# A change to a kernel

A Trainium2 kernel in raw Bass. Each change is traced through the code before it is run; then its result is given, and at the end why.

## The inputs

From the reference program:

~~~python
D_MODEL = 1024
BATCH = 1
SEQ = 512
DEPTH = 2
DEC_BATCH = 8
DEC_SEQ = 1
PAST_LEN = 4096
PAGE_SIZE = 128
N_EVEN = (DEPTH + 1) // 2
N_ODD = DEPTH // 2
GLA_HEADS = 4
GLA_DK = D_MODEL // 16
GLA_DV = D_MODEL // 8
GLA_K_WIDTH = GLA_HEADS * GLA_DK
GLA_V_WIDTH = GLA_HEADS * GLA_DV
GATE_RANK = 16
GATE_NORMALIZER = 16.0
POOL_WINDOWS = (2, 4, 8, 16)
POOL_GROUPS = len(POOL_WINDOWS)
POOL_WIDTH = D_MODEL // 2
POOL_GROUP_WIDTH = POOL_WIDTH // POOL_GROUPS
POOL_BUF = max(POOL_WINDOWS) - 1
EVEN_IN = 2 * GLA_K_WIDTH + 2 * GLA_V_WIDTH + GATE_RANK + POOL_WIDTH
RET_HEADS = 4
RET_DK = D_MODEL // RET_HEADS
RET_DV = 2 * RET_DK
RET_QK_WIDTH = RET_HEADS * RET_DK
RET_V_WIDTH = RET_HEADS * RET_DV
ODD_IN = 2 * RET_QK_WIDTH + 2 * RET_V_WIDTH
ROPE_BASE = 10000.0
D_FF = -(-8 * D_MODEL // (3 * 256)) * 256
CHUNK = 64
EPS = 1e-6
kernel_name = "hybrid_gla_pool_retnet_step"
_drawn_inputs = setup_inputs
def setup_inputs(seed: int = 0) -> dict:
    key = jax.random.key(seed)
    ks = jax.random.split(key, 24)
    f32 = jnp.float32
    def nrm(k, shape, scale):
        return jax.random.normal(k, shape, f32) * scale
    return {
        "x_prompt": nrm(ks[0], (BATCH, SEQ, D_MODEL), 1.0),
        "x_sample": nrm(ks[1], (DEC_BATCH, DEC_SEQ, D_MODEL), 1.0),
        "state_gla": nrm(ks[2], (N_EVEN, DEC_BATCH, GLA_HEADS, GLA_DK, GLA_DV), 0.5),
        "state_pool": nrm(ks[3], (N_EVEN, DEC_BATCH, POOL_BUF, POOL_WIDTH), 1.0),
        "state_ret": nrm(ks[4], (N_ODD, DEC_BATCH, RET_HEADS, RET_DK, RET_DV), 1.0),
        "norm_mix": 1.0 + nrm(ks[5], (DEPTH, D_MODEL), 0.02),
        "norm_ffn": 1.0 + nrm(ks[6], (DEPTH, D_MODEL), 0.02),
        "norm_final": 1.0 + nrm(ks[7], (D_MODEL,), 0.02),
        "w_in_even": nrm(ks[8], (N_EVEN, D_MODEL, EVEN_IN), D_MODEL ** -0.5),
        "w_gate_b": nrm(ks[9], (N_EVEN, GATE_RANK, GLA_K_WIDTH), GATE_RANK ** -0.5),
        "b_gate": nrm(ks[10], (N_EVEN, GLA_K_WIDTH), 0.1),
        "gla_gain": 1.0 + nrm(ks[11], (N_EVEN, GLA_DV), 0.02),
        "pool_w": nrm(ks[12], (N_EVEN, POOL_GROUPS, POOL_GROUP_WIDTH, POOL_GROUP_WIDTH),
                       POOL_GROUP_WIDTH ** -0.5),
        "pool_scale": 1.0 + nrm(ks[13], (N_EVEN, POOL_WIDTH), 0.02),
        "w_out_even": nrm(ks[14], (N_EVEN, GLA_V_WIDTH + POOL_WIDTH, D_MODEL),
                          (GLA_V_WIDTH + POOL_WIDTH) ** -0.5),
        "w_in_odd": nrm(ks[15], (N_ODD, D_MODEL, ODD_IN), D_MODEL ** -0.5),
        "w_out_odd": nrm(ks[16], (N_ODD, RET_V_WIDTH, D_MODEL), RET_V_WIDTH ** -0.5),
        "w_ffn_gate": nrm(ks[17], (DEPTH, D_MODEL, D_FF), D_MODEL ** -0.5),
        "w_ffn_up": nrm(ks[18], (DEPTH, D_MODEL, D_FF), D_MODEL ** -0.5),
        "w_ffn_down": nrm(ks[19], (DEPTH, D_FF, D_MODEL), D_FF ** -0.5),
    }
def setup_inputs(seed=0):
    import zlib
    import numpy as np
    out = dict(_drawn_inputs(seed))
    spreads = {}
    factors = {'norm_ffn': 2.875, 'norm_final': 2.864, 'gla_gain': 5.311, 'pool_scale': 3.709}
    for name, (base, spread) in spreads.items():
        noise = np.random.default_rng([zlib.crc32(name.encode()), seed]).standard_normal(out[name].shape)
        drawn = base * np.exp(spread * noise) if base else spread * noise
        out[name] = __import__('jax').numpy.asarray(drawn.astype(out[name].dtype))
    for name, factor in factors.items():
        out[name] = (out[name] * factor).astype(out[name].dtype)
    return out
~~~

## The kernel

This version passes the check below. Parts that the changes do not touch are left out, as marked.

~~~python
from contextlib import ExitStack
import numpy as np
import concourse.bass as bass
from concourse import mybir
F32 = mybir.dt.float32
F32R = mybir.dt.float32r
ACT = mybir.ActivationFunctionType
ALU = mybir.AluOpType
ds = bass.ds
P = 128
DM, KT = 1024, 8
NP_, NS, T = 512, 8, 520
HT = T // 2
BLK = NP_ // P
FT = 22
CH = 64
NCH = NP_ // CH
W_FULL, W_DOWN = 2048, 11 * P
HEADS = 4
EPS = 1e-6
N_E, N_EO, N_F, N_D, N_OI, N_OO = 8, 4, FT, 16, 24, 8
# ... lines 22 to 25 left out
C_OI = C_D[0] + N_D
C_OO = C_OI + N_OI
# ... lines 28 to 33 left out
M_EO = len(E_ORDER)
M_F = [M_EO + 8, 0]
M_D = [M_F[0] + 2 * FT, 0]
M_OI = M_D[0] + 8
# ... lines 38 to 43 stand in the diff
    at = nc.alloc_sbuf_tensor_at
    cursor = [16544]
    def fixed(name, shape, dt):
        t = at(name, shape, dt, offset=cursor[0])
        cursor[0] += (int(np.prod(shape[1:])) * 4 + 31) // 32 * 32
        return t
    TB = T * 4
    raw = [fixed(f"raw{i}", [P, W_FULL], F32) for i in range(2)]
    whi = [fixed(f"whi{i}", [P, W_FULL], F32R) for i in range(2)]
    wlo = [fixed(f"wlo{i}", [P, W_FULL], F32R) for i in range(2)]
    x = fixed("x", [P, KT, T], F32)
    h = [fixed("h_hi", [P, KT, T], F32R), fixed("h_lo", [P, KT, T], F32R)]
# ... lines 56 to 63 stand in the diff
    rr = fixed("rr", [P, 20], F32)
    R, TOP = cursor[0], 229344
    def region(name, shape, dt, off):
        size = int(np.prod(shape[1:])) * 4
        assert R + off + size <= TOP, (name, R + off + size - TOP)
        return at(name, shape, dt, offset=R + off), off + size
# ... lines 70 to 75 left out
    states, _ = region("states", [P, 2, NCH, P], F32, o)
    ex, o = region("ex", [P, 2, T], F32, o3)
    kdtok, _ = region("kdtok", [P, BLK, 256], F32, o3)
# ... lines 79 to 81 left out
    gsil, _ = region("gsil", [P, 4, T], F32, o)
# ... lines 83 to 85 left out
    evs, _ = region("evs", [NS, 512], F32, o)
# ... lines 87 to 99 left out
    pout, o = region("pout", [P, 4, NS + 1, 15], F32, o)
    o32, oh = region("o32", [P, 16, T], F32, 0)
    o_lo, _ = region("o_lo", [P, 16, T], F32R, 0)
    o_hi, _ = region("o_hi", [P, 16, T], F32R, oh)
# ... lines 104 to 109 stand in the diff
    ktok, o = region("ktok", [P, BLK, 256], F32, o)
    rg, o = region("rg", [P, 4, T], F32, o)
# ... lines 112 to 119 stand in the diff
        ps = [ctx.enter_context(nc.psum_tensor(f"ps{i}", [P, 2, 512], F32)) for i in range(2)]
        ax = [ctx.enter_context(nc.psum_tensor(f"ax{i}", [P, 512], F32)) for i in range(4)]
        s_raw = [sem("raw0_loaded"), sem("raw1_loaded")]
        s_whi, s_wlo = sem("weights_hi"), sem("weights_lo")
        s_mm, s_out, s_half = sem("mtile_done"), sem("mtile_taken"), sem("half_mtile_done")
        s_x = [sem(f"x{i}_loaded") for i in range(4)]
        s_vec, s_ones, s_id, s_wa = sem("vec_loaded"), sem("ones_loaded"), sem("ident_loaded"), sem("wa_loaded")
        s_reset, s_wgb, s_gsl, s_poolw, s_pbuf, s_invc = [sem(n + "_loaded") for n in
                                                         ("reset", "wgb", "gs", "poolw", "pbuf", "invc")]
        s_eps = sem("eps_set")
        s_hhi, s_hlo = sem("h_hi_written"), sem("h_lo_written")
        s_sq, s_acc = sem("x_squared"), sem("squares_summed")
        s_ms, s_rt, s_rr, s_bc, s_rstd = (sem("mean_square"), sem("rms"), sem("rms_inverted"),
                                          sem("rstd_spread"), sem("rstd_written"))
        s_sg, s_hid, s_hidhi, s_hidlo = sem("silu_gate"), sem("hidden"), sem("hidden_hi"), sem("hidden_lo")
        s_wah, s_wal, s_z1, s_sp, s_la, s_b, s_eb, s_enb = [sem(n) for n in (
            "wa_hi_written", "wa_lo_written", "z_written", "softplus_step", "log_decay", "decay_summed",
            "decay_exp", "decay_exp_inv")]
        s_qe, s_ke, s_dl, s_edl, s_kd, s_gsd = [sem(n) for n in (
            "q_decayed", "k_decayed", "decay_to_end", "decay_to_end_exp", "k_decayed_to_end", "gla_dec_decayed")]
        s_vt, s_vtc, s_at, s_atc, s_am = [sem(n) for n in (
            "gla_v_turned", "gla_v_taken", "gla_att", "gla_att_taken", "gla_att_masked")]
        s_kt, s_ktc, s_vb, s_dn, s_u, s_st = [sem(n) for n in (
            "gla_kv_turned", "gla_kv_taken", "gla_v_spread", "gla_dec_state", "gla_chunk_kv", "gla_states")]
        s_o, s_oc, s_od, s_odc, s_osq = [sem(n) for n in (
            "gla_o", "gla_o_taken", "gla_dec_o", "gla_dec_o_taken", "gla_o_squared")]
        s_oms, s_ort, s_orr, s_obc, s_on = [sem(n) for n in (
            "gla_ms", "gla_rms", "gla_rms_inverted", "gla_rstd_spread", "gla_o_normed")]
        s_gs, s_og, s_ophi, s_oplo = sem("gla_silu"), sem("gla_gated"), sem("op_hi_written"), sem("op_lo_written")
        s_pl, s_pm, s_rows = sem("pool_step"), sem("pooled"), sem("pool_rows_written")
        s_es = sem("even_stores")
        r_cs, r_csr, r_d = sem("ret_tables_loaded"), sem("ret_tables_scaled"), sem("ret_decay_loaded")
        r_rp, r_rot, r_ks = sem("ret_rope_products"), sem("ret_rotated"), sem("ret_dec_k")
        r_tr, r_trc, r_sc, r_p = sem("ret_turned"), sem("ret_turned_taken"), sem("ret_scores"), sem("ret_probs")
        r_pv, r_pvc, r_st, r_stc, r_sto = [sem(n) for n in (
            "ret_pv", "ret_pv_taken", "ret_state", "ret_state_taken", "ret_state_stored")]
        r_in = [sem(f"ret_dec_in{i}") for i in range(4)]
# ... lines 157 to 162 stand in the diff
        s_ohi, s_olo = sem("o_hi_written"), sem("o_lo_written")
        s_y, s_yst = sem("y_written"), sem("y_stored")
        s_astep, s_pstep = sem("scalar_step"), sem("gpsimd_step")
        block = ctx.enter_context(nc.Block())
        def halves(t, i):
            return t[:, ds(i, 1), :].rearrange("p a (b n) -> p (a b) n", b=2)
        def flat(t, i):
            return t[:, ds(i, 1), :].rearrange("p a n -> p (a n)")
        def two(t):
# ... lines 172 to 174 left out
        def want(eng, s, v):
            if not isinstance(v, int) or v > 0:
                eng.wait_ge(s, v)
# ... lines 178 to 181 left out
        def _(sp):
            def load(c, slot, src, idx, n):
                if not isinstance(c, int) or c >= 2:
                    sp.wait_ge(s_whi, c - 1)
                    sp.wait_ge(s_wlo, c - 1)
                sp.dma_start(raw[slot][:, 0:n],
                             src[ds(idx, 1)].rearrange("a p n -> p (a n)")).then_inc(s_raw[slot], 16)
# ... lines 189 to 223 left out
        def _(act):
# ... lines 225 to 274 left out
            def pool_hi(q):
                act.wait_ge(s_mm, E_AT[f"p{q}"] + 1)
                act.activation(halves(op_hi, 4 + q), mt(E_AT[f"p{q}"]), ACT.Copy,
                               scale=vec[:, V_PS + q:V_PS + q + 1]).then_inc(s_ophi, 1)
# ... lines 279 to 308 left out
            for q in range(HEADS):
                act.wait_ge(s_og, q + 1)
                act.activation(op_hi[:, q, :], tmp[q][:], ACT.Copy).then_inc(s_ophi, 1)
# ... lines 312 to 315 left out
            def ffn(l):
                c0, m0, d0, dm = C_F[l], M_F[l], C_D[l], M_D[l]
                nrm = 1 + 2 * l
                def pair(i, size, first=False):
                    for j in range(2):
# ... lines 321 to 324 left out
                        act.wait_ge(s_out, m0 + 2 * n + 1)
                        want(act, s_hid, g)
                        act.activation(t1[:], t0[:], ACT.Silu).then_inc(s_sg, 1)
# ... lines 328 to 330 left out
                        act.activation(flat(hid_hi, n), t3[:], ACT.Copy).then_inc(s_hidhi, 1)
# ... lines 332 to 335 left out
                def down(m, size):
                    if size:
                        hi(d0 + 2 * m + 2, 0, size, (s_half, KT * l + m + 1))
                    if l == 0:
                        h_hi(2, m, (s_out, dm + m + 1))
                    if size:
                        hi(d0 + 2 * m + 3, 1, size, (s_mm, dm + m + 1))
                with act.Fori(0, KT - 1) as m:
# ... lines 344 to 363 stand in the diff
                def chunk(n):
                    hi(C_OI + 6 * hh + n + 2, n % 2, W_FULL, (s_mm, m0 + 2 * n + 2))
# ... lines 366 to 394 stand in the diff
                    settled()
                    for b in range(2):
# ... lines 397 to 404 stand in the diff
                    act.activation(o32[:, ds(4 * hh + q, 1), 0:NP_].rearrange("p a n -> p (a n)"), ax[q % 2][:],
                                   ACT.Copy).then_inc(r_pvc, 1)
                def state(q):
                    act.wait_ge(r_st, 2 * hh + q + 1)
                    act.activation(rst[:, q, :], ax[q][:], ACT.Copy).then_inc(r_stc, 1)
# ... lines 410 to 431 stand in the diff
                    h_hi(3, n, (s_out, M_OO + n + 1))
                    hi(C_OO + n + 2, j, W_FULL, (s_mm, M_OO + n + 1))
            ffn(1)
            root(4)
        @block.vector
        def _(dve):
            def lo(c, slot, size):
                dve.wait_ge(s_whi, c + 1)
                dve.tensor_tensor(wlo[slot][:, 0:size], raw[slot][:, 0:size], whi[slot][:, 0:size].bitcast(F32),
                                  ALU.subtract).then_inc(s_wlo, 1)
            def h_lo(n, m):
                dve.wait_ge(s_hhi, 8 * n + m + 1)
                dve.scalar_tensor_tensor(out=flat(h[1], m), in0=flat(x, m), scalar=gain(n, m),
                                         in1=flat(h[0], m).bitcast(F32), op0=ALU.mult,
                                         op1=ALU.subtract).then_inc(s_hlo, 1)
# ... lines 447 to 449 left out
            def taken(m, par, out, other=None, op=ALU.mult):
                dve.wait_ge(s_mm, m + 1)
                dve.tensor_tensor(out, ps[par][:, :, 0:HT], two(rstd) if other is None else other, op).then_inc(s_out, 1)
            dve.wait_ge(s_wah, 1)
            dve.tensor_tensor(wa_lo[:], wa_raw[:], wa_hi[:].bitcast(F32), ALU.subtract).then_inc(s_wal, 1)
# ... lines 455 to 617 left out
            def ffn(l):
                c0, m0, d0, dm = C_F[l], M_F[l], C_D[l], M_D[l]
                def pair(i, size, first=False):
                    for j in range(2):
                        n = 2 * i + j
                        g = FT * l + n
                        if first and j == 0:
# ... lines 625 to 628 left out
                            else:
                                for q in range(4):
                                    dve.wait_ge(r_so[q], 16 * HEADS * NS // 4)
# ... lines 632 to 634 left out
                        dve.wait_ge(s_out, m0 + 2 * n + 2)
                        dve.wait_ge(s_sg, g + 1)
                        want(dve, s_hidhi, g)
                        dve.tensor_tensor(t3[:], t2[:], t1[:], ALU.mult).then_inc(s_hid, 1)
                        lo(c0 + n + 2, j, size)
                        dve.wait_ge(s_hidhi, g + 1)
                        dve.tensor_tensor(flat(hid_lo, n), t3[:], flat(hid_hi, n).bitcast(F32),
                                          ALU.subtract).then_inc(s_hidlo, 1)
# ... lines 643 to 658 left out
                down(KT - 1, (dm + 1) % 2, W_FULL if l == 0 else 0)
            ffn(0)
            def finish_invert(hp):
# ... lines 662 to 676 stand in the diff
                def chunk(n):
                    lo(C_OI + 6 * hh + n + 2, n % 2, W_FULL)
                if first:
                    invert(2)
                    dve.wait_ge(s_rstd, 3)
                    dve.wait_ge(r_cs, 16)
# ... lines 683 to 695 stand in the diff
                    want(dve, r_sg, 4 * hh)
                    for u in range(2):
                        dve.wait_ge(s_mm, m0 + t + u + 1)
# ... lines 699 to 708 stand in the diff
                rope(4, rq, 0)
# ... lines 710 to 722 stand in the diff
                    dve.wait_ge(r_d, 16 * (hh + 1))
# ... lines 724 to 761 stand in the diff
                    residual(M_OO + n, (M_OO + j) % 2, n)
                    h_lo(3, n)
                    lo(C_OO + n + 2, j, W_FULL)
# ... lines 765 to 767 left out
            for m in range(KT):
                dve.scalar_tensor_tensor(out=x[:, m, :], in0=x[:, m, :], scalar=gain(4, m), in1=rstd[:], op0=ALU.mult,
                                         op1=ALU.mult).then_inc(s_y, 1)
        @block.gpsimd
        def _(pool):
            pool.memset(eps[:], EPS).then_inc(s_eps, 1)
            def squares(n, m, ready):
                pool.wait_ge(*ready)
                if m == 0:
                    if n:
                        pool.wait_ge(s_ms, n)
                    pool.tensor_tensor(acc[:], x[:, m, :], x[:, m, :], ALU.mult).then_inc(s_acc, 1)
                else:
                    pool.wait_ge(s_acc, 8 * n + m)
                    pool.tensor_tensor(sq[:], x[:, m, :], x[:, m, :], ALU.mult).then_inc(s_sq, 1)
                    pool.wait_ge(s_sq, 7 * n + m)
                    pool.tensor_tensor(acc[:], acc[:], sq[:], ALU.add).then_inc(s_acc, 1)
# ... lines 785 to 798 left out
            pool.wait_ge(s_mm, E_AT["p3"] + 1)
            for q in range(HEADS):
# ... lines 801 to 804 left out
                pool.tensor_tensor((sq, acc)[q % 2][:], ev[:, q, :], ev[:, q, :], ALU.mult).then_inc(s_osq, 1)
# ... lines 806 to 809 left out
            def dec_load(hh, b):
                pool.dma_start(sring[:, b % 4, :, :].rearrange("p t n -> p (t n)"),
                               io["ret_in"][ds(4 * b + hh, 1)].rearrange("a p n -> p (a n)")).then_inc(r_in[b % 4], 16)
            def finish_squares(hp):
                pool.wait_ge(r_osc, hp + 1)
                for q in range(4):
                    dst = acc if q == 0 else sq
                    src = flat(o32, 4 * hp + q)
                    if q:
                        pool.wait_ge(r_acc, 4 * hp + q)
                    pool.tensor_tensor(dst[:], src, src, ALU.mult).then_inc(r_sq if q else r_acc, 1)
                    if q:
                        pool.wait_ge(r_sq, 3 * hp + q)
                        pool.tensor_tensor(acc[:], acc[:], sq[:], ALU.add).then_inc(r_acc, 1)
            def head(hh, last=False):
                first = isinstance(hh, int) and hh == 0
                if not first:
                    finish_squares(hh - 1)
                for b in range(NS):
                    pool.wait_ge(r_sn, 8 * hh + b + 1)
                    pool.sem_inc(s_pstep, 1)
                    pool.dma_start(io["ret_s"][ds(4 * b + hh, 1)].rearrange("a p n -> p (a n)"),
                                   sring[:, b % 4, :, :].rearrange("p t n -> p (t n)")).then_inc(r_so[b % 4], 16)
# ... lines 833 to 839 stand in the diff
                        pool.wait_ge(r_p, 4 * hh + 4)
                        pool.sem_inc(s_pstep, 1)
                        pool.dma_start(dec[:], io["dec"][ds(hh + 1, 1)].rearrange("a p n -> p (a n)")).then_inc(r_d, 16)
                pool.wait_ge(r_stc, 2 * hh + 2)
                pool.sem_inc(s_pstep, 1)
# ... lines 845 to 850 stand in the diff
            pool.wait_ge(s_ms, 3)
            head(0)
            with pool.Fori(1, HEADS - 1) as hh:
                head(hh)
            head(HEADS - 1, last=True)
            finish_squares(HEADS - 1)
            pool.wait_ge(r_ms, 4)
            for n, m0 in ((3, M_OO), (4, M_D[1])):
                for m in range(KT):
# ... lines 860 to 866 stand in the diff
                    if before:
                        before(kx)
                    for q, (a, b) in enumerate(((0, 0), (0, 1), (1, 0))):
                        for t in range(2):
                            ins = pe.matmul(ps[par][:, t, 0:HT], lhs(a, kw), rhs[b][:, kx, HT * t:HT * t + HT],
# ... lines 872 to 878 stand in the diff
                return lhs
            KS = [(k, k) for k in range(KT)]
            def mean_square(src, col, sem_):
                for i, (a, _, _) in enumerate(BLOCKS):
                    ins = pe.matmul(ax[3][:, col + i:col + i + 1], src[:, a:a + P], ones[:, 0:1], start=True, stop=True)
# ... lines 884 to 1045 left out
            for n in range(N_EO):
                pe.wait_ge(s_wlo, C_EO + n + 1)
                for j in range(2):
                    m = M_EO + 2 * n + j
                    product(m, m % 2, EO_KS, weights(n % 2, P * j, 256), (op_hi, op_lo), True, True,
                            before=(lambda k: pe.wait_ge(s_oplo, (k - 4 if k >= 4 else k + 4) + 1)) if n + j == 0 else None)
            def norm_inside(n):
                def after(k):
# ... lines 1054 to 1058 left out
            def ffn(l):
                c0, m0, d0, dm = C_F[l], M_F[l], C_D[l], M_D[l]
                def pair(i, first=False):
                    for j in range(2):
                        n = 2 * i + j
                        pe.wait_ge(s_wlo, c0 + n + 1)
                        for u in range(2):
                            start = first and j == 0 and u == 0
                            product(m0 + 2 * n + u, (m0 + u) % 2, KS, weights(j, P * u, 256), h, True, True,
                                    before=h_ready(1 + 2 * l) if start else None,
                                    after=norm_inside(1 + 2 * l) if start else None)
# ... lines 1070 to 1075 left out
                with pe.Fori(0, KT // 2) as i:
                    for u in range(2):
                        m = 2 * i + u
                        for half in range(2):
                            pe.wait_ge(s_wlo, d0 + 2 * m + half + 1)
                            product(dm + m, (dm + u) % 2, [(k, 11 * half + k) for k in range(11)], weights(half, 0, P),
# ... lines 1082 to 1093 stand in the diff
            def finish_spread(hp):
                pe.wait_ge(r_rr, hp + 1)
                spread(2, 72, 0, r_bc)
            def head(hh):
                m0 = M_OI + 12 * hh
                first = isinstance(hh, int) and hh == 0
                def tile_(t):
                    if t % 2 == 0:
                        pe.wait_ge(s_wlo, C_OI + 6 * hh + t // 2 + 1)
                    start = first and t == 0
                    product(m0 + t, (M_OI + t) % 2, KS, weights((t // 2) % 2, P * (t % 2), 256), h, True, True,
                            before=h_ready(2) if start else None, after=norm_inside(2) if start else None)
                def turn_v(b):
# ... lines 1107 to 1109 left out
                    else:
                        pe.wait_ge(r_trc, 7 * hh + b - 1)
                    pe.wait_ge(s_out, m0 + 4)
                    for q in range(4):
                        ins = pe.transpose(ax[b % 2][:, P * q:P * q + P], rv[:, q, P * b:P * b + P], ident[:])
# ... lines 1115 to 1122 stand in the diff
                def scores(j):
                    pe.wait_ge(r_rot, 4 * hh + 4)
                    pe.wait_ge(*((r_trc, 7 * hh + 3 + j) if j < 2 else (r_p, 4 * hh + j - 1)))
                    for t in range(2):
                        ins = pe.matmul(ax[j % 2][:, 0:NP_ - P * j], rk[:, t, P * j:P * j + P], rq[:, t, P * j:NP_],
# ... lines 1128 to 1136 left out
                def pv(q):
                    pe.wait_ge(*((r_trc, 7 * hh + 6 + q) if q < 2 else (r_pvc, 4 * hh + q - 1)))
                    at_ = 0
                    for j in range(BLK):
                        n = NP_ - P * j
                        ins = pe.matmul(ax[q % 2][:, P * j:NP_], vtok[:, j, P * q:P * q + P], prob[:, at_:at_ + n],
                                        start=(j == 0), stop=(j == BLK - 1))
                        at_ += n
                    ins.then_inc(r_pv, 1)
                def state(q):
                    pe.wait_ge(r_pvc, 4 * hh + 3 + q)
                    for j in range(BLK):
                        ins = pe.matmul(ax[q][:], ktok[:, j, P * q:P * q + P], vtok[:, j, :], start=(j == 0), stop=(j == BLK - 1))
                    ins.then_inc(r_st, 1)
# ... lines 1151 to 1179 stand in the diff
                spread_v(0)
# ... lines 1181 to 1222 stand in the diff
def columns(w, n):
    k = w.shape[0] // P
    return w.reshape(k, P, -1, n).transpose(2, 1, 0, 3).reshape(-1, P, k * n)
def down_chunks(w):
# ... lines 1227 to 1229 left out
    return np.stack([g, u], axis=3).transpose(2, 1, 0, 3, 4).reshape(FT, P, W_FULL)
def tables():
# ... lines 1232 to 1238 left out
    dec = np.stack([np.where(t >= s, g ** np.maximum(t - s, 0).astype(np.float64), 0.0) / 16 for g in gamma]).astype(f)
    kscale = np.stack([g ** (NP_ - 1.0 - P * b - np.arange(P)) / 16 for g in gamma for b in range(BLK)], axis=1)
    gm = np.tile(gamma[None, :], (P, 1))
    reset = np.ones((P, NP_), f)
    reset[:, ::CH] = 0
# ... lines 1244 to 1250 stand in the diff
    v = {k: np.asarray(a) for k, a in inputs.items()}
    c = tables()
    tiles = lambda a: a.reshape(-1, P).T
    we, wo = v["w_in_even"][0], v["w_in_odd"][0]
    cols = []
    for hh in range(HEADS):
# ... lines 1257 to 1292 left out
~~~

## The check

Each version is built for the chip and then run in the instruction-level simulator with its race detector on. The run must end, and the outputs must be finite and agree with the reference within bounds. A version can fail by a data race, a semaphore race, a deadlock, NaN or inf, wrong values, a read of memory that it has not written, or a refusal by the build. The simulator fills memory that was never written with NaN and refuses most reads of bytes that still belong to an earlier tile. The race detector takes semaphore waits and drains, with what follows from them, as order. Queue order serves between TensorE's matmuls and transposes, except in the row-tile case below; on another engine it does not order a compute instruction's write after an earlier compute instruction's read, whatever the distance. It also counts as data races, when nothing orders them, two engines on one PSUM bank and 32-partition quadrant, reads included; two matmuls from different row tiles of one tiling mode into one bank and quadrant; and two Pool instructions in which different Q7 cores both read or both write the same 16 partitions, the cores being counted from each operand's start partition. A wait on an engine's compute instruction covers its earlier compute instructions. Most reads of SBUF or PSUM bytes last written under another tensor's name are refused, padding included.

## Change 1, to the kernel above

~~~diff
--- before.py
+++ after.py
@@ -38,6 +38,7 @@
 M_OO = M_OI + 48
 M_F[1] = M_OO + 8
 M_D[1] = M_F[1] + 2 * FT
+OO_ORDER = [8, 9, 10, 11, 4, 5, 0, 1, 2, 3, 6, 7, 12, 13, 14, 15]
 AFTER_O, AFTER_OD = "g2", "g3"
 V_GAIN, V_GLA, V_PS, V_BG, V_KS, V_GM, V_N = 0, 40, 41, 45, 47, 63, 67
 def build(nc, io):
@@ -56,8 +57,9 @@
     rstd, acc, sq, rs, t0, t1, t2, t3 = [fixed(n, [P, T], F32)
                                          for n in ("rstd", "acc", "sq", "rs", "t0", "t1", "t2", "t3")]
     tmp = [t0, t1, t2, t3]
+    RS_OFF = cursor[0] - 5 * ((TB + 31) // 32 * 32)
     ident = fixed("ident", [P, P], F32)
-    ones = fixed("ones", [P, 8], F32)
+    ones = fixed("ones", [P, 16], F32)
     vec = fixed("vec", [P, V_N], F32)
     eps = fixed("eps", [P, 8], F32)
     rt = fixed("rt", [P, 20], F32)
@@ -104,6 +106,7 @@
     rq, o = region("rq", [P, 2, T], F32, oh)
     rst, _ = region("rst", [P, 2, 512], F32, o)
     rk, o = region("rk", [P, 2, T], F32, o)
+    PROB_OFF = o
     prob, _ = region("prob", [P, 1280], F32, o)
     rv, o = region("rv", [P, 4, T], F32, o)
     vtok, o = region("vtok", [P, BLK, 512], F32, o)
@@ -112,8 +115,15 @@
     dec, o = region("dec", [P, NP_], F32, o)
     cs, o = region("cs", [P, 2, T], F32, o)
     sring, o = region("sring", [P, 4, 2, 512], F32, o)
-    vs, o = region("vs", [NS, 512], F32, o)
+    vs, o = region("vs", [64, 512], F32R, o)
     ks, o = region("ks", [P, 2, NS], F32, o)
+    qs, o = region("qs", [P, 2, NS], F32, o)
+    vsel, o = region("vsel", [P, NS], F32R, o)
+    osel, o = region("osel", [P, P + NS], F32R, o)
+    TAIL = 5632
+    assert TAIL >= 1280 * 4 and TAIL + 2048 <= 4 * TB
+    th, _ = region("th", [P, 512], F32R, PROB_OFF + TAIL)
+    tl = at("tl", [P, 512], F32R, offset=RS_OFF)
     with ExitStack() as ctx:
         def sem(name):
             return ctx.enter_context(nc.semaphore(name))
@@ -157,6 +167,10 @@
         r_so = [sem(f"ret_dec_stored{i}") for i in range(4)]
         r_g, r_vb, r_sn, r_os, r_osc = [sem(n) for n in (
             "ret_dec_decayed", "ret_v_spread", "ret_dec_state", "ret_dec_o", "ret_dec_o_taken")]
+        r_z = sem("ret_dec_v_zeroed")
+        r_vl, r_sel, r_ta, r_qs, r_th, r_tl, r_osr, r_ot, r_rc = [sem(n) for n in (
+            "ret_dec_v_lo", "ret_selectors", "ret_dec_q0", "ret_dec_qsum", "ret_dec_sum_hi", "ret_dec_sum_lo",
+            "ret_dec_o_rows", "ret_dec_o_turned", "ret_rstd_copied")]
         r_sq, r_acc, r_ms, r_rt, r_rr, r_bc = [sem(n) for n in (
             "ret_o_squared", "ret_squares", "ret_ms", "ret_rms", "ret_rms_inverted", "ret_rstd_spread")]
         r_sg, r_on, r_gd = sem("ret_silu"), sem("ret_normed"), sem("ret_gated")
@@ -344,20 +358,39 @@
                     down(m, W_DOWN)
                 down(KT - 1, W_FULL if l == 0 else 0)
             ffn(0)
+            act.wait_ge(s_mm, M_OI)
+            act.activation(vsel[:], ones[:, 8:16], ACT.Copy).then_inc(r_sel, 1)
+            act.wait_ge(s_out, M_OI)
+            act.activation(osel[:], rstd[:, 0:P + NS], ACT.Copy, scale=0.0).then_inc(r_sel, 1)
+            act.wait_ge(r_sel, 2)
+            act.activation(osel[:, NS - 1:NS], ones[:, 1:2], ACT.Copy).then_inc(r_sel, 1)
             def finish_o(hp):
                 act.wait_ge(r_os, 8 * hp + 8)
+                act.activation(acc[0:NS, 0:512], ax[3][0:NS, :], ACT.Copy).then_inc(r_osr, 1)
+                act.wait_ge(r_ot, hp + 1)
                 settled()
-                act.activation(o32[:, ds(4 * hp, 4), NP_:T], ax[3][:, 0:32].rearrange("p (b d) -> p d b", d=4),
+                act.activation(o32[:, ds(4 * hp, 4), NP_:T], ax[3][:, 0:32].rearrange("p (d b) -> p d b", d=4),
                                ACT.Copy).then_inc(r_osc, 1)
             def finish_root(hp):
                 act.wait_ge(r_ms, hp + 1)
                 act.activation(rt[:, 0:5], ax[3][:, 64:69], ACT.Sqrt, bias=eps[:, 0:1], scale=2.0).then_inc(r_rt, 1)
+            def finish_copy(hp):
+                act.wait_ge(r_bc, hp + 1)
+                act.activation(rs[:, 0:NP_], ax[2][:], ACT.Copy)
+                act.activation(rs[:, NP_:T], ax[3][:, 72:72 + NS], ACT.Copy).then_inc(r_rc, 1)
             def decay(hh, b):
                 n = 8 * hh + b
                 act.wait_ge(r_in[b % 4], 16 * (2 * hh + b // 4 + 1))
                 settled()
                 act.activation(sring[:, b % 4].rearrange("p t n -> p (t n)"), sring[:, b % 4].rearrange("p t n -> p (t n)"),
                                ACT.Copy, scale=vec[:, ds(V_GM + hh, 1)]).then_inc(r_g, 1)
+            def q_first(hh, b):
+                act.wait_ge(r_sn, 8 * hh + b + 1)
+                act.activation(sq[:, 0:512], sring[:, b % 4, 0, :], ACT.Copy, scale=qs[:, 0, b:b + 1]).then_inc(r_ta, 1)
+            def sum_hi(hh, b):
+                want(act, r_os, 8 * hh + b)
+                act.wait_ge(r_qs, 8 * hh + b + 1)
+                act.activation(th[:], sq[:, 0:512], ACT.Copy).then_inc(r_th, 1)
             def head(hh):
                 m0 = M_OI + 12 * hh
                 first = isinstance(hh, int) and hh == 0
@@ -366,29 +399,38 @@
                 if first:
                     root(2)
                 else:
-                    finish_o(hh - 1)
+                    q_first(hh - 1, 7)
+                    sum_hi(hh - 1, 7)
                 chunk(0)
                 if not first:
-                    finish_root(hh - 1)
+                    finish_o(hh - 1)
                 chunk(1)
                 for b in range(BLK):
                     act.wait_ge(r_tr, 7 * hh + b + 1)
                     act.activation(vtok[:, b, :], ax[b % 2][:], ACT.Copy).then_inc(r_trc, 1)
                     if b == 1:
                         chunk(2)
+                if not first:
+                    finish_root(hh - 1)
+                    finish_copy(hh - 1)
+                chunk(3)
                 act.wait_ge(r_tr, 7 * hh + 5)
-                act.activation(vs[:], ax[3][0:NS, :], ACT.Copy).then_inc(r_trc, 1)
-                chunk(3)
-                for b in range(2):
-                    decay(hh, b)
+                act.activation(vs[0:NS, :], ax[3][0:NS, :], ACT.Copy).then_inc(r_trc, 1)
+                decay(hh, 0)
+                decay(hh, 1)
                 def silu(q):
                     act.wait_ge(s_out, m0 + 8 + q + 1)
-                    act.activation(flat(rg, q), tmp[q][:], ACT.Silu).then_inc(r_sg, 1)
+                    if not first:
+                        act.wait_ge(r_gd, 4 * hh)
+                    act.activation(rg[:, q, :], tmp[q][:], ACT.Silu).then_inc(r_sg, 1)
                 silu(0)
                 decay(hh, 2)
+                q_first(hh, 0)
                 silu(1)
                 chunk(4)
+                sum_hi(hh, 0)
                 decay(hh, 3)
+                q_first(hh, 1)
                 silu(2)
                 for q in range(2):
                     act.wait_ge(r_tr, 7 * hh + 6 + q)
@@ -397,8 +439,12 @@
                         a = act.activation(ktok[:, 2 * q + b, :], ax[q][:, 256 * b:256 * b + 256], ACT.Copy,
                                            scale=vec[:, ds(V_KS + 4 * hh + 2 * q + b, 1)])
                     a.then_inc(r_trc, 1)
+                sum_hi(hh, 1)
+                q_first(hh, 2)
                 silu(3)
                 chunk(5)
+                sum_hi(hh, 2)
+                q_first(hh, 3)
                 def pv(q):
                     act.wait_ge(r_pv, 4 * hh + q + 1)
                     settled()
@@ -410,22 +456,41 @@
                 pv(0)
                 decay(hh, 4)
                 pv(1)
+                sum_hi(hh, 3)
+                q_first(hh, 4)
                 pv(2)
                 decay(hh, 5)
                 pv(3)
+                sum_hi(hh, 4)
+                q_first(hh, 5)
                 decay(hh, 6)
                 state(0)
+                sum_hi(hh, 5)
+                q_first(hh, 6)
                 decay(hh, 7)
                 state(1)
+                sum_hi(hh, 6)
             head(0)
             with act.Fori(1, HEADS) as hh:
                 head(hh)
+            q_first(HEADS - 1, 7)
+            sum_hi(HEADS - 1, 7)
+            def out_hi(n):
+                k = OO_ORDER[n]
+                act.activation(o_hi[:, k, :], o32[:, k, :], ACT.Copy).then_inc(s_ohi, 1)
+            for n in range(8):
+                out_hi(n)
+            act.wait_ge(r_sto, 16 * HEADS)
+            out_hi(8)
+            out_hi(9)
             finish_o(HEADS - 1)
+            out_hi(10)
+            out_hi(11)
             finish_root(HEADS - 1)
-            act.wait_ge(r_gd, 16)
-            act.wait_ge(r_sto, 16 * HEADS)
-            for k in range(16):
-                act.activation(o_hi[:, k, :], o32[:, k, :], ACT.Copy).then_inc(s_ohi, 1)
+            finish_copy(HEADS - 1)
+            for q in range(4):
+                act.wait_ge(r_gd, 4 * (HEADS - 1) + q + 1 if q < 2 else 16)
+                out_hi(12 + q)
             with act.Fori(0, N_OO // 2) as i:
                 for j in range(2):
                     n = 2 * i + j
@@ -662,15 +727,28 @@
                 dve.wait_ge(r_rt, hp + 1)
                 dve.reciprocal(rr[:, 0:5], rt[:, 0:5]).then_inc(r_rr, 1)
             def finish_gate(hp, q):
-                dve.wait_ge(r_bc, hp + 1)
-                dve.tensor_tensor(o32[:, ds(4 * hp + q, 1), 0:NP_].rearrange("p a n -> p (a n)"),
-                                  o32[:, ds(4 * hp + q, 1), 0:NP_].rearrange("p a n -> p (a n)"), ax[2][:], ALU.mult)
-                dve.tensor_tensor(o32[:, ds(4 * hp + q, 1), NP_:T].rearrange("p a n -> p (a n)"),
-                                  o32[:, ds(4 * hp + q, 1), NP_:T].rearrange("p a n -> p (a n)"),
-                                  ax[3][:, 72:72 + NS], ALU.mult).then_inc(r_on, 1)
+                o = flat(o32, 4 * hp + q)
+                dve.wait_ge(r_rc, hp + 1)
+                dve.wait_ge(r_sg, 4 * hp + q + 1)
+                dve.tensor_tensor(o, o, rs[:], ALU.mult).then_inc(r_on, 1)
                 dve.wait_ge(r_on, 4 * hp + q + 1)
-                dve.wait_ge(r_sg, 4 * hp + q + 1)
-                dve.tensor_tensor(flat(o32, 4 * hp + q), flat(o32, 4 * hp + q), flat(rg, q), ALU.mult).then_inc(r_gd, 1)
+                dve.tensor_tensor(o, o, flat(rg, q), ALU.mult).then_inc(r_gd, 1)
+            def new_state(hh, b):
+                dve.wait_ge(r_vb, 8 * hh + b + 1)
+                dve.wait_ge(r_g, 8 * hh + b + 1)
+                dve.wait_ge(r_ks, hh + 1)
+                for t in range(2):
+                    a = dve.scalar_tensor_tensor(out=sring[:, b % 4, t, :], in0=ax[2][:], scalar=ks[:, t, b:b + 1],
+                                                 in1=sring[:, b % 4, t, :], op0=ALU.mult, op1=ALU.add)
+                a.then_inc(r_sn, 1)
+            def q_sum(hh, b):
+                dve.wait_ge(r_ta, 8 * hh + b + 1)
+                dve.scalar_tensor_tensor(out=sq[:, 0:512], in0=sring[:, b % 4, 1, :], scalar=qs[:, 1, b:b + 1],
+                                         in1=sq[:, 0:512], op0=ALU.mult, op1=ALU.add).then_inc(r_qs, 1)
+            def sum_lo(hh, b):
+                want(dve, r_os, 8 * hh + b)
+                dve.wait_ge(r_th, 8 * hh + b + 1)
+                dve.tensor_tensor(tl[:], sq[:, 0:512], th[:].bitcast(F32), ALU.subtract).then_inc(r_tl, 1)
             def head(hh):
                 m0 = M_OI + 12 * hh
                 first = isinstance(hh, int) and hh == 0
@@ -683,13 +761,16 @@
                     for i in range(2):
                         dve.tensor_tensor(cs[:, i, :], cs[:, i, :], rstd[:], ALU.mult).then_inc(r_csr, 1)
                 for t in range(4):
+                    if t == 2 and not first:
+                        dve.wait_ge(r_os, 8 * hh)
                     taken(m0 + t, (M_OI + t) % 2, halves(rv, t))
+                    if t == 0 and not first:
+                        q_sum(hh - 1, 7)
+                        sum_lo(hh - 1, 7)
                     if t == 1:
                         chunk(0)
                     if t == 3:
                         chunk(1)
-                if not first:
-                    finish_invert(hh - 1)
                 dve.wait_ge(r_csr, 2)
                 def rope(t, dst, k):
                     want(dve, r_rot, 4 * hh + 2 * k)
@@ -699,10 +780,6 @@
                         src = ps[(M_OI + t + u) % 2][:, :, 0:HT]
                         dve.tensor_tensor(two(tmp[u]), src, halves(cs, 0), ALU.mult)
                         dve.tensor_tensor(two(tmp[2 + u]), src, halves(cs, 1), ALU.mult).then_inc(s_out, 1)
-                        if not first:
-                            for q in range(2):
-                                if k == 0:
-                                    finish_gate(hh - 1, 2 * u + q)
                     dve.wait_ge(s_out, m0 + t + 2)
                     dve.tensor_tensor(dst[:, 0, :], t0[:], t3[:], ALU.subtract).then_inc(r_rot, 1)
                     dve.tensor_tensor(dst[:, 1, :], t1[:], t2[:], ALU.add).then_inc(r_rot, 1)
@@ -710,13 +787,19 @@
                 chunk(2)
                 if not first:
                     dve.wait_ge(r_sto, 16 * hh)
+                    finish_invert(hh - 1)
                 rope(6, rk, 1)
                 chunk(3)
                 dve.wait_ge(r_rot, 4 * hh + 4)
+                dve.tensor_copy(qs[:], rq[:, :, NP_:T])
                 dve.tensor_scalar(ks[:], rk[:, :, NP_:T], 1.0 / 16, None, ALU.mult).then_inc(r_ks, 1)
+                dve.wait_ge(r_trc, 7 * hh + 5)
+                dve.wait_ge(r_z, 1)
+                dve.tensor_tensor(vs[32:32 + NS, :], ax[3][0:NS, :], vs[0:NS, :].bitcast(F32), ALU.subtract).then_inc(r_vl, 1)
+                if not first:
+                    for q in range(4):
+                        finish_gate(hh - 1, q)
                 def g_tile(q):
-                    if not first:
-                        dve.wait_ge(r_gd, 4 * hh)
                     taken(m0 + 8 + q, (M_OI + q) % 2, two(tmp[q]))
                 def probs(j):
                     dve.wait_ge(r_sc, 4 * hh + j + 1)
@@ -724,38 +807,45 @@
                     n = NP_ - P * j
                     at_ = sum(NP_ - P * i for i in range(j))
                     dve.tensor_tensor(prob[:, at_:at_ + n], ax[j % 2][:, 0:n], dec[:, 0:n], ALU.mult).then_inc(r_p, 1)
-                def new_state(b):
-                    dve.wait_ge(r_vb, 8 * hh + b + 1)
-                    dve.wait_ge(r_g, 8 * hh + b + 1)
-                    dve.wait_ge(r_ks, hh + 1)
-                    for t in range(2):
-                        a = dve.scalar_tensor_tensor(out=sring[:, b % 4, t, :], in0=ax[2][:], scalar=ks[:, t, b:b + 1],
-                                                     in1=sring[:, b % 4, t, :], op0=ALU.mult, op1=ALU.add)
-                    a.then_inc(r_sn, 1)
                 g_tile(0)
                 probs(0)
                 probs(1)
-                new_state(0)
+                new_state(hh, 0)
+                q_sum(hh, 0)
                 g_tile(1)
                 chunk(4)
                 probs(2)
                 probs(3)
-                new_state(1)
+                sum_lo(hh, 0)
+                new_state(hh, 1)
+                q_sum(hh, 1)
                 g_tile(2)
-                new_state(2)
+                sum_lo(hh, 1)
+                new_state(hh, 2)
+                q_sum(hh, 2)
                 g_tile(3)
                 chunk(5)
-                for b in range(3, 8):
-                    new_state(b)
+                for b in range(2, 7):
+                    sum_lo(hh, b)
+                    new_state(hh, b + 1)
+                    if b < 6:
+                        q_sum(hh, b + 1)
             head(0)
             with dve.Fori(1, HEADS) as hh:
                 head(hh)
+            q_sum(HEADS - 1, 7)
+            sum_lo(HEADS - 1, 7)
+            def out_lo(n):
+                k = OO_ORDER[n]
+                dve.wait_ge(s_ohi, n + 1)
+                dve.tensor_tensor(o_lo[:, k, :], o32[:, k, :], o_hi[:, k, :].bitcast(F32), ALU.subtract).then_inc(s_olo, 1)
+            for n in range(12):
+                out_lo(n)
             finish_invert(HEADS - 1)
             for q in range(4):
                 finish_gate(HEADS - 1, q)
-            for k in range(16):
-                dve.wait_ge(s_ohi, k + 1)
-                dve.tensor_tensor(o_lo[:, k, :], o32[:, k, :], o_hi[:, k, :].bitcast(F32), ALU.subtract).then_inc(s_olo, 1)
+            for n in range(12, 16):
+                out_lo(n)
             with dve.Fori(0, N_OO // 2) as i:
                 for j in range(2):
                     n = 2 * i + j
@@ -833,7 +923,7 @@
                     if b + 3 < NS or not last:
                         if b or not first:
                             pool.wait_ge(r_so[(b + 3) % 4], 16 * (2 * hh + (b + 3) // 4))
-                            pool.wait_ge(r_os, 8 * hh + b)
+                            pool.wait_ge(r_qs, 8 * hh + b)
                             pool.sem_inc(s_pstep, 1)
                         dec_load(hh + (b + 3) // NS, (b + 3) % NS)
                     if b == 1 and not last:
@@ -845,6 +935,7 @@
                 pool.dma_start(io["ret_p"][ds(hh, 1)].rearrange("a p n -> p (a n)"),
                                rst[:].rearrange("p t n -> p (t n)")).then_inc(r_sto, 16)
             pool.wait_ge(s_mm, M_OI)
+            pool.memset(vs[:].bitcast(F32), 0.0).then_inc(r_z, 1)
             pool.dma_start(dec[:], io["dec"][0]).then_inc(r_d, 16)
             for b in range(3):
                 dec_load(0, b)
@@ -860,7 +951,7 @@
                     squares(n, m, (s_out, m0 + m + 1))
         @block.tensor
         def _(pe):
-            def product(m, par, ks_, lhs, rhs, first, last, before=None, after=None):
+            def product(m, par, ks_, lhs, rhs, first, last, before=None, after=None, count=True):
                 if first:
                     want(pe, s_out, m - 1)
                 for n, (kw, kx) in enumerate(ks_):
@@ -872,7 +963,8 @@
                                             start=(first and n == 0 and q == 0), stop=(last and n == len(ks_) - 1 and q == 2))
                     if after:
                         after(n)
-                ins.then_inc(s_mm if last else s_half, 1)
+                if count:
+                    ins.then_inc(s_mm if last else s_half, 1)
             def weights(slot, col, cols, rows=None):
                 def lhs(a, k):
                     return (whi, wlo)[a][slot][:, k * cols + col:k * cols + col + P]
@@ -1082,12 +1174,20 @@
                                     (hid_hi, hid_lo), half == 0, half == 1, before=hid_ready if u == 0 else None)
             ffn(0)
             def dec_out(hh, b):
-                pe.wait_ge(r_sn, 8 * hh + b + 1)
+                if b == 0:
+                    pe.wait_ge(r_vl, hh + 1)
+                    if isinstance(hh, int) and hh == 0:
+                        pe.wait_ge(r_sel, 3)
+                pe.wait_ge(r_tl, 8 * hh + b + 1)
+                for part in (th, tl):
+                    ins = pe.matmul(ax[3][:], osel[:, NS - 1 - b:NS - 1 - b + P], part[:], start=(b == 0 and part is th),
+                                    stop=(b == NS - 1 and part is tl))
+                ins.then_inc(r_os, 1)
+            def turn_out(hp):
+                pe.wait_ge(r_osr, hp + 1)
                 for d in range(4):
-                    for t in range(2):
-                        ins = pe.matmul(ax[3][:, 4 * b + d:4 * b + d + 1], sring[:, b % 4, t, P * d:P * d + P],
-                                        rq[:, t, NP_ + b:NP_ + b + 1], start=(t == 0), stop=(t == 1))
-                ins.then_inc(r_os, 1)
+                    ins = pe.transpose(ax[3][:, NS * d:NS * d + NS], acc[0:NS, P * d:P * d + P], ident[0:NS, 0:NS])
+                ins.then_inc(r_ot, 1)
             def finish_sum(hp):
                 pe.wait_ge(r_acc, 4 * hp + 4)
                 mean_square(acc, 64, r_ms)
@@ -1115,8 +1215,7 @@
                     ins.then_inc(r_tr, 1)
                 def turn_vs():
                     if not first:
-                        pe.wait_ge(r_osc, hh)
-                        pe.wait_ge(r_gd, 4 * hh)
+                        pe.wait_ge(r_rc, hh)
                     for q in range(4):
                         ins = pe.transpose(ax[3][0:NS, P * q:P * q + P], rv[:, q, NP_:T], ident[:])
                     ins.then_inc(r_tr, 1)
@@ -1151,29 +1250,34 @@
                 def spread_v(b):
                     want(pe, r_sn, 8 * hh + b)
                     if b == 0:
-                        pe.wait_ge(r_trc, 7 * hh + 5)
+                        pe.wait_ge(r_vl, hh + 1)
                         if first:
+                            pe.wait_ge(r_sel, 3)
                             pe.wait_ge(s_rstd, 3)
-                    pe.matmul(ax[2][:], ident[0:NS, b:b + 1].to_broadcast([NS, P]), vs[:], start=True, stop=True).then_inc(r_vb, 1)
+                    pe.matmul(ax[2][:], vsel[0:64, b:b + 1].to_broadcast([64, P]), vs[:], start=True, stop=True).then_inc(r_vb, 1)
                 tile_(0)
                 if not first:
+                    dec_out(hh - 1, 6)
+                tile_(1)
+                if not first:
                     dec_out(hh - 1, 7)
-                tile_(1)
                 tile_(2)
                 if not first:
-                    finish_sum(hh - 1)
+                    turn_out(hh - 1)
                 tile_(3)
-                if not first:
-                    finish_spread(hh - 1)
                 tile_(4)
                 turn_v(0)
                 turn_v(1)
                 tile_(5)
                 turn_v(2)
                 turn_v(3)
+                if not first:
+                    finish_sum(hh - 1)
                 tile_(6)
+                if not first:
+                    finish_spread(hh - 1)
+                tile_(7)
                 turn_vs()
-                tile_(7)
                 tile_(8)
                 scores(0)
                 scores(1)
@@ -1181,42 +1285,52 @@
                 tile_(9)
                 scores(2)
                 scores(3)
-                dec_out(hh, 0)
                 spread_v(1)
                 tile_(10)
                 turn_k(0)
                 turn_k(1)
-                dec_out(hh, 1)
+                dec_out(hh, 0)
                 spread_v(2)
                 tile_(11)
+                dec_out(hh, 1)
+                spread_v(3)
                 pv(0)
                 pv(1)
                 dec_out(hh, 2)
-                spread_v(3)
+                spread_v(4)
                 pv(2)
+                pv(3)
                 dec_out(hh, 3)
-                spread_v(4)
-                pv(3)
-                dec_out(hh, 4)
                 spread_v(5)
                 state(0)
-                dec_out(hh, 5)
+                dec_out(hh, 4)
                 spread_v(6)
                 state(1)
-                dec_out(hh, 6)
+                dec_out(hh, 5)
                 spread_v(7)
             head(0)
             with pe.Fori(1, HEADS) as hh:
                 head(hh)
-            dec_out(HEADS - 1, 7)
-            finish_sum(HEADS - 1)
-            finish_spread(HEADS - 1)
-            with pe.Fori(0, N_OO // 2) as i:
+            last = HEADS - 1
+            def out_part(n, a, b, after=None):
+                if a == 0:
+                    pe.wait_ge(s_wlo, C_OO + n + 1)
+                product(M_OO + n, (M_OO + n) % 2, [(k, k) for k in OO_ORDER[a:b]], weights(n % 2, 0, P), (o_hi, o_lo),
+                        a == 0, b == 16, before=(lambda k: pe.wait_ge(s_olo, OO_ORDER.index(k) + 1)) if n == 0 else None,
+                        after=after, count=b == 16)
+            out_part(0, 0, 12, lambda n: {1: lambda: dec_out(last, 6), 5: lambda: dec_out(last, 7),
+                                          9: lambda: turn_out(last)}.get(n, lambda: None)())
+            out_part(1, 0, 12)
+            finish_sum(last)
+            finish_spread(last)
+            out_part(0, 12, 16)
+            out_part(1, 12, 16)
+            with pe.Fori(1, N_OO // 2) as i:
                 for j in range(2):
                     n = 2 * i + j
                     pe.wait_ge(s_wlo, C_OO + n + 1)
-                    product(M_OO + n, (M_OO + j) % 2, [(k, k) for k in range(16)], weights(j, 0, P), (o_hi, o_lo), True,
-                            True, before=(lambda k: pe.wait_ge(s_olo, k + 1)) if j == 0 else None)
+                    product(M_OO + n, (M_OO + j) % 2, [(k, k) for k in OO_ORDER], weights(j, 0, P), (o_hi, o_lo), True,
+                            True)
             ffn(1)
             norm_sum(4)
             norm_spread(4)
@@ -1244,7 +1358,9 @@
     inv = np.stack([1.0 / np.minimum(2 << g, np.arange(16) + 1.0) for g in range(4)])
     return dict(cs=cs, dec=dec, kscale=kscale.astype(f), gm=gm.astype(f), reset=reset,
                 invc=np.tile(inv[None], (P, 1, 1)).astype(f), ident=np.eye(P, dtype=f),
-                ones=np.full((P, 8), 1.0 / DM, f))
+                ones=np.concatenate([np.full((P, 1), 1.0 / DM), np.ones((P, 7)),
+                                     (np.arange(P)[:, None] % 32 == np.arange(8)) & (np.arange(P)[:, None] < 64)],
+                                    axis=1).astype(f))
 def kernel(**inputs):
     import concourse.bacc as bacc
     from concourse.bass_utils import run_bass_kernel_spmd
~~~

### Trace

1. Hunks in order.
 - `OO_ORDER`: order of the 16 k-tiles in the odd output product.
 - `RS_OFF`, `ones` widened to 16, `PROB_OFF`; `vs` becomes [64,512] F32R; new `qs`, `vsel`, `osel`; `th` in the tail of `rv`; `tl` over `rs`.
 - New semaphores `r_z` to `r_rc`.
 - Scalar engine: selectors, new `finish_o`, `finish_copy`, `q_first`, `sum_hi`, reordered head, early `out_hi`.
 - Vector engine: gate from `rs`, `q_sum`, `sum_lo`, `vs` low part, early `out_lo`.
 - Pool: load wait becomes `r_qs`; memset of `vs`.
 - Tensor engine: `dec_out` accumulates in `ax[3]`, `turn_out`, `spread_v` with K=64, split `out_part`.
 - Tables: `ones` columns 8 to 15.

2. Space, in bytes. The cursor starts at 16544. Six weight slots add 49152 (65696), `x` 16640 (82336), `h` 33280 (115616), eight T rows 16640 (132256). `ident` 512, `ones` 64, `vec` 288, `eps` 32, `rt` 96 and `rr` 96 give R = 133344. The limit leaves 96000. Regions: o32 to 33280, rq 37440, rk 41600, rv 49920, vtok 58112, ktok 62208, rg 70528, dec 72576, cs 76736, sring 93120, vs 95168, ks 95232, qs 95296, vsel 95328, osel 95872. It fits, with 128 bytes spare.

3. Do the new overlays hold live bytes? `RS_OFF` is the cursor less five rows of 2080, so it is `rs`. `th` spans rv bytes 5632 to 7680, that is `rv` tiles 2 and 3; `prob` ends at 5120. `sum_hi(hh,0)` writes `th` after `r_qs`, which follows `r_vb` from `spread_v(0)`, issued after `turn_vs`; matmuls complete in program order, so the `rv` reads are over. The next head rewrites `rv` tile 2 only after `dve.wait_ge(r_os, 8 * hh)`. Both overlays close. For `tl`, `finish_gate` waits `r_on` after each read of `rs`, and `finish_copy` rewrites all 520 columns before the next read.

4. Is `sq` overwritten too soon? `q_first(b+1)` waits `r_sn` at 8hh+b+2; that `new_state` follows `sum_lo(b)` on the vector queue, and `sum_lo(b)` waited `r_th`, so both reads of `sq` are covered. Against Pool's `finish_squares(hh-1)`: `new_state(hh,0)` follows `finish_invert(hh-1)`, which follows `r_rt`, `r_ms` and `r_acc` at 4hp+4. Closed.

5. Bank `ax[3]`. The chain is `dec_out` 7, `finish_o` read, `r_osr`, `turn_out`, `r_ot`, `finish_o` read, `r_osc`, squares, `finish_sum`, `finish_root`, `r_rr`, `finish_spread`, `finish_copy`, `r_rc`, `turn_vs`. Then `r_vl` precedes `dec_out(hh,0)`. Every change of engine has its wait. The eight `dec_out` calls use start once, at b=0, and no other code writes `ax[3]` until `turn_out`. The Trainium skill says `first_mm` clears the bank's bits over the written quadrants, so a single start is what this group needs. `osel[:, 7-b:135-b]` has its one at output row b, as wanted.

6. Operands. `vs[32:40]` is formed from PSUM and one SBUF input, so no two SBUF inputs start in different quadrants. `vsel` selects rows b and 32+b, summing high and low. Rows 8 to 31 and 40 to 63 are zeroed by the memset, with `r_z` waited before the low part. The scalar copy into `vs[0:8]` waits `r_tr` from a `turn_vs` after the tiles; whether it is ordered behind the memset depends on the Pool chain: `decay` comes later, but `turn_vs` follows tile 0, which needs norm 2, and Pool's `s_ms` 3 wait comes after the memset. Pool's own squares for norm 2 and their place are in left-out or nearby lines, so this stays a small open point.

7. Waits inside a middle head, hh=1. PE runs tile 0, `dec_out(0,6)`, tile 1, `dec_out(0,7)`. Scalar begins with `q_first(0,7)`, then `sum_hi(0,7)`, which wants `r_os` 7, given by `dec_out(0,6)`. Tile 0 needs only `h`, loaded weights and `s_out` m0-1, all available from head 0. So the pair resolves. Vector does `taken(m0)`, `q_sum(0,7)`, `sum_lo(0,7)` and resolves too. Later, `sum_hi(3)` wants `r_os` 8hh+3 from `dec_out(hh,2)`, which PE issues after `pv(1)`; scalar has already taken `pv(0)` and `pv(1)`. `sum_hi(6)` wants 8hh+6 from `dec_out(hh,5)`, after `state(1)`. No cycle inside a head.

8. The last head's tail, hh=3. PE's head ends with `dec_out(3,5)` and `spread_v(7)`, so `r_os` stands at 24+6 = 30. What gives 31? Only `dec_out(last, 6)`, which has moved into the output product: `{1: lambda: dec_out(last, 6), ...}`, called by `after(n)` once n=1 is done.

9. What must PE pass first? `out_part(0, 0, 12, ...)` has `before=(lambda k: pe.wait_ge(s_olo, OO_ORDER.index(k) + 1)) if n == 0`. At its first step kx=8, the index is 0, so PE waits `s_olo` ≥ 1; at kx=9 it waits `s_olo` ≥ 2. Both waits precede `dec_out(last, 6)`.

10. Who raises `s_olo`? Only `out_lo`, on the vector queue after `q_sum(HEADS - 1, 7)` and `sum_lo(HEADS - 1, 7)`. `sum_lo(3,7)` begins with `want(dve, r_os, 8 * hh + b)`, that is `r_os` ≥ 31, a positive integer, so the wait is emitted. The vector engine therefore stands at 31 before any `out_lo`.

11. Could the scalar side break it? `sum_hi(HEADS - 1, 7)` has `want(act, r_os, 8 * hh + b)`, again 31, before `out_hi(0)`. So `s_ohi` stays at 0 as well, and `out_lo(0)` would lack its input even if vector moved on. PE waits for `s_olo` 1; vector and scalar wait for `r_os` 31; `r_os` 31 comes only from PE after that wait. The cycle is closed whatever the timing.

12. Could another `r_os` increment lift the count? The printed increments of `r_os` are one per `dec_out`: eight per head for heads 0 to 2 make 24, six in head 3 make 30. None remains.

13. The early `out_hi` overlays, briefly. k=8 to 11 cover vtok and 128 bytes of ktok, finished at `state(1)`; k=6 and 7 cover `th` and come after `finish_o`; k=2 and 3 cover `rst` after `r_sto`; k=13 to 15 cover `rg` behind `r_gd`. These would be ordered, but they are never reached.

14. Ranking. The circular wait at the tail is certain on every schedule. The memset order in step 6 is only unproved. The forecast is a hang: PE at `s_olo` 1, scalar and vector at `r_os` 31, with the other queues stopping behind them.

Verdict before the run: it deadlocks (chance of passing: 3 in 100).

### Result

The version failed with a data race.

~~~text
RaceCondition: Single-core race (core 0)
WRITE(vs_116) without proper synchronization with prior op WRITE(vs_116) which is Pool instruction #67, but this WRITE is only synchronized with Pool instructions through #66.
Prior Instruction I-2880 :  PL Memset wait:S[mtile_done]>=83 out=[dt.float32@vs_116_set:[[512, 64], [1, 512]]] mode=Const constant=0  update:S[ret_dec_v_zeroed]++1
Current Instruction I-756 : ACT Activation wait:S[ret_turned]>=5 out=[dt.float32r@vs_116_set:[[512, 8], [1, 512]]] in=[dt.float32@ax3_set:[[512, 8], [1, 512]], 0, 1, 0] func=ActivationFunctionType.Copy  update:S[ret_turned_taken]++1
~~~

## Trying a fix

The message names two writes of vs: Pool's memset, #67, which waits mtile_done 83 and raises ret_dec_v_zeroed (r_z), and the scalar copy into vs[0:NS, :], which waits only ret_turned 5 (r_tr). Step 6 left this pair open. The order known to the copy ends at Pool #66. The change added the memset over all 64 rows, and only the vector subtraction waits r_z. The copy must wait r_z too, directly before it, where each head's row write stands. That cures the message, but steps 8 to 12 hold: head 3 leaves r_os at 30, both sides want 31, and dec_out(last, 6) stands behind s_olo 1 and 2. It is likewise placed wrongly by the change, so it moves ahead of the first out_part.

~~~diff
--- before.py
+++ after.py
@@ -416,4 +416,5 @@
                 chunk(3)
                 act.wait_ge(r_tr, 7 * hh + 5)
+                act.wait_ge(r_z, 1)
                 act.activation(vs[0:NS, :], ax[3][0:NS, :], ACT.Copy).then_inc(r_trc, 1)
                 decay(hh, 0)
@@ -1319,5 +1320,6 @@
                         a == 0, b == 16, before=(lambda k: pe.wait_ge(s_olo, OO_ORDER.index(k) + 1)) if n == 0 else None,
                         after=after, count=b == 16)
-            out_part(0, 0, 12, lambda n: {1: lambda: dec_out(last, 6), 5: lambda: dec_out(last, 7),
+            dec_out(last, 6)
+            out_part(0, 0, 12, lambda n: {5: lambda: dec_out(last, 7),
                                           9: lambda: turn_out(last)}.get(n, lambda: None)())
             out_part(1, 0, 12)
~~~

The memset needs only finished FFN tiles, so waiting for r_z closes no cycle, and r_z stays at 1 for later heads. dec_out(last, 6) needs r_tl 31, which rests on r_os 30, already given. Then both sides pass 31; dec_out(last, 7) stands behind only six output tiles and turn_out behind ten, all available before finish_o needs them. The counts are unchanged. The remaining risk is a further race in code the first run never reached, or in left-out lines. Chance of passing: 77 in 100.

The patched version passed the check.

The run confirms that with both hunks the version passes; it was not run on a chip. The `r_z` wait cures the race; after head 0 it adds nothing. No run showed the hang or tested either hunk alone. Moving `dec_out(last, 6)` gives up its place inside the output product. "The memset needs only finished FFN tiles" is too narrow: Pool's earlier instructions also stand before it.

## Why change 1 failed

Engines run independently and are ordered only by semaphores, as the Trainium skill has it; a chain that reaches back only to Pool #66 does not reach the memset, which is #67. Before the change `vs` had eight rows and no memset, so there was no second writer to order.

The values on a chip could be harmed. A late memset would erase the high part. The vector engine's subtraction would then store all of v in the low rows, rounded once, so precision would be lost.

The trace in hindsight. Step 6 reached the right pair and let it go: "Pool's `s_ms` 3 wait comes after the memset", so "this stays a small open point". A wait that Pool performs after its memset orders nothing for the scalar engine. Listing who waits for `r_z` would have shown only `dve.wait_ge(r_z, 1)`. The printed `pool.wait_ge(s_mm, M_OI)`, the memset and then `pool.wait_ge(s_ms, 3)` were enough to see that this wait does not order the copy.

Step 14 then ranked this as "only unproved" below the tail hang, although the copy runs in head 0 and the hang is in the tail.

Steps 8 to 12 hold by the code, but the first run stopped before the tail, so no run showed that hang. The patched version lacks it, since `dec_out(last, 6)` now comes before `out_part(0, 0, 12, ...)`.

To carry over. When a change clears a buffer on one engine and fills part of it on others, check that every writer of the cleared bytes is ordered after the clear, for instance by a wait of its own or through other engines' waits, on the clear's semaphore or on that of a later compute instruction or an explicit drain of the clearing engine. A semaphore chain that goes back only to the clearing engine's earlier instructions does not order it.
